# A change to a kernel

A Trainium2 kernel in Tile for eight cores. Each change is traced through the code before it is run; then its result is given, and at the end why.

## The inputs

From the reference program:

~~~python
D_MODEL = 1024
BATCH = 1
SEQ = 256
DEPTH = 1
N_MEM = 256
EPS = 1e-6
GLA_HEADS = 4
GLA_DK = D_MODEL // 16
GLA_DV = D_MODEL // 8
GLA_RANK = 16
GLA_GATE_NORMALIZER = 16.0
GLA_CHUNK = 64
MOBA_HEADS = 4
MOBA_DH = D_MODEL // 16
MOBA_BLOCK = 256
MOBA_TOPK = 3
MOBA_QBLOCK = 128
MEM_HEADS = 4
MEM_DH = D_MODEL // 16
GLA_QK_W = GLA_HEADS * GLA_DK
GLA_V_W = GLA_HEADS * GLA_DV
MOBA_W = MOBA_HEADS * MOBA_DH
MEM_W = MEM_HEADS * MEM_DH
D_MIX = GLA_V_W + MOBA_W + MEM_W
IN_SPLITS = (GLA_QK_W, GLA_QK_W, GLA_V_W, GLA_V_W, GLA_RANK, MOBA_W, MOBA_W, MOBA_W, MEM_W)
D_IN = sum(IN_SPLITS)
N_GROUPS = 4
EXPERTS_PER_GROUP = 8
N_EXPERTS = N_GROUPS * EXPERTS_PER_GROUP
MOE_TOPK = 2
MOE_FF = D_MODEL // 2
MOE_BLOCK = 128
kernel_name = 'hymba_gla_moba_mem_hmoe_layer'
_drawn_inputs = setup_float32
def setup_float32(seed: int = 0) -> dict:
    key = jax.random.key(0)
    ks = jax.random.split(key, 24)
    L = DEPTH
    def nrm(k, shape, fan_in):
        return jax.random.normal(k, shape, jnp.float32) * fan_in ** -0.5
    def gain(k, shape):
        return 1.0 + 0.02 * jax.random.normal(k, shape, jnp.float32)
    return {
        'x': jax.random.normal(ks[0], (BATCH, SEQ, D_MODEL), jnp.float32),
        'mem': jax.random.normal(ks[1], (BATCH, N_MEM, D_MODEL), jnp.float32),
        'attn_norm_g': gain(ks[2], (L, D_MODEL)),
        'mem_norm_g': gain(ks[3], (L, D_MODEL)),
        'w_in': nrm(ks[4], (L, D_MODEL, D_IN), D_MODEL),
        'w_gla_gk': nrm(ks[5], (L, GLA_RANK, GLA_QK_W), GLA_RANK),
        'b_gla_gk': 0.1 * jax.random.normal(ks[6], (L, GLA_QK_W), jnp.float32),
        'gla_out_norm_g': gain(ks[7], (L, GLA_DV)),
        'moba_q_norm_g': gain(ks[8], (L, MOBA_DH)),
        'moba_k_norm_g': gain(ks[9], (L, MOBA_DH)),
        'w_mem_kv': nrm(ks[10], (L, D_MODEL, 2 * MEM_W), D_MODEL),
        'mem_q_norm_g': gain(ks[11], (L, MEM_DH)),
        'mem_k_norm_g': gain(ks[12], (L, MEM_DH)),
        'w_out': nrm(ks[13], (L, D_MIX, D_MODEL), D_MIX),
        'ffn_norm_g': gain(ks[14], (L, D_MODEL)),
        'w_router_group': nrm(ks[15], (L, D_MODEL, N_GROUPS), D_MODEL),
        'b_router_group': 0.01 * jax.random.normal(ks[16], (L, N_GROUPS), jnp.float32),
        'w_router_expert': nrm(ks[17], (L, N_GROUPS, D_MODEL, EXPERTS_PER_GROUP), D_MODEL),
        'b_router_expert': 0.01 * jax.random.normal(ks[18], (L, N_GROUPS, EXPERTS_PER_GROUP), jnp.float32),
        'w_gate': nrm(ks[19], (L, N_EXPERTS, D_MODEL, MOE_FF), D_MODEL),
        'w_up': nrm(ks[20], (L, N_EXPERTS, D_MODEL, MOE_FF), D_MODEL),
        'w_down': nrm(ks[21], (L, N_EXPERTS, MOE_FF, D_MODEL), MOE_FF),
    }
def setup_float32(seed=0):
    import zlib
    import numpy as np
    out = dict(_drawn_inputs(seed))
    spreads = {}
    factors = {'mem_norm_g': 8.0,
     'gla_out_norm_g': 25.131,
     'moba_q_norm_g': 29.929,
     'moba_k_norm_g': 29.432,
     'mem_q_norm_g': 8.0,
     'mem_k_norm_g': 8.0,
     'b_router_group': 62.178,
     'b_router_expert': 25.006,
     'b_gla_gk': 2.903,
     'ffn_norm_g': 8.0}
    for name, (base, spread) in spreads.items():
        noise = np.random.default_rng([zlib.crc32(name.encode()), seed]).standard_normal(out[name].shape)
        drawn = base * np.exp(spread * noise) if base else spread * noise
        out[name] = jnp.asarray(drawn.astype(out[name].dtype))
    for name, factor in factors.items():
        out[name] = (out[name] * factor).astype(out[name].dtype)
    return out
def setup_inputs():
    return {k: jnp.asarray(v).astype(jnp.bfloat16) for k, v in setup_float32(0).items()}
~~~

## The kernel

This version passes the check below. Parts that the changes do not touch are left out, as marked.

~~~python
import numpy as np
import concourse.bass as bass
from concourse import mybir
F32 = mybir.dt.float32
BF = mybir.dt.bfloat16
U8 = mybir.dt.uint8
ALU = mybir.AluOpType
ACT = mybir.ActivationFunctionType
AX = mybir.AxisListType
EPS = 1e-6
NEG = -1.0e30
G8 = [list(range(8))]
CAP = 32
CAP = 32
ORDERED = {mybir.EngineType.PE, mybir.EngineType.Activation, mybir.EngineType.DVE, mybir.EngineType.Pool}
CAP = 32
def input_shard_spec():
    ax = ("core_a", "core_b", "hbm")
    return {
        "w_gate": (None, ax),
        "w_up": (None, ax),
        "w_down": (None, ax),
    }
def kernel(tc, ins, outs):
    nc = tc.nc
    V, S, P, T = nc.vector, nc.scalar, nc.gpsimd, nc.tensor
# ... lines 27 to 29 left out
    NS = mybir.DependencyInfo(mybir.DependencyClass.NoSync, mybir.DependencyReason.DATA)
    SY = mybir.DependencyInfo(mybir.DependencyClass.Sync, mybir.DependencyReason.DATA)
    def behind(later, earlier):
        tc.add_manual_dep(later.ins, earlier.ins.name, NS, reason="order")
    with tc.sbuf_pool(name="sb", bufs=1) as sb, tc.psum_pool(name="pp", bufs=8) as pp:
        def ps(shape, dt=F32, name="ps"):
            return pp.tile(shape, dt, name=name, tag="bank")
        cur = [sb]
        def st(shape, dt, name):
            return cur[0].tile(shape, dt, name=name, tag=name)
        def flat(a):
            return a.rearrange("p a b -> p (a b)")
        pro = tc.manual_schedule(engines=ORDERED)
# ... lines 43 to 45 left out
        S.dma_start(out=x_sb[:, 0], in_=ins["x"][0, 0:128])
# ... lines 47 to 82 left out
        ident = st([128, 128], F32, "ident")
        P.memset(ident[:], 0.0)
        P.affine_select(out=ident[:], in_=ident[:], pattern=[[-1, 128]], compare_op=ALU.not_equal, fill=1.0, base=0, channel_multiplier=1)
        dps = ps([128, 512], F32, "dps")
        def warm(n, o):
            for _ in range(n):
                T.matmul(o, lhsT=dum[:, 0:128], rhs=dum[:, 0:o.shape[1]], start=True, stop=True)
        warm(3, dps[:])
        def gains(src, name):
            gp_ = ps([128, 8], BF, "gtp")
            T.transpose(gp_[:], src[:], identb[0:8, 0:8])
            g = st([128, 8], F32, name)
            V.tensor_copy(g[:], gp_[:])
            return g
        def rsqrt(o, v, scale, name):
            ln = st(list(v.shape), F32, name + "_ln")
            S.activation(ln[:], v, ACT.Ln, bias=epst[0:v.shape[0], 0:1], scale=scale)
            S.activation(o, ln[:], ACT.Exp, scale=-0.5)
# ... lines 101 to 103 left out
            def __init__(self, src, name):
                self.src = src
                self.hi = [st([128, 256], BF, name + "h%d" % k) for k in range(8)]
                self.lo = [st([128, 256], BF, name + "l%d" % k) for k in range(8)]
                self.tp = [ps([128, 2, 256], BF, "tp") for b in range(4)]
            def ev(self, k):
                g, tp = self.gT[:, k:k + 1], self.tp[k // 2][:, k % 2]
                S.activation(self.hi[k][:], tp, ACT.Copy, scale=g)
                V.scalar_tensor_tensor(self.lo[k][:], tp, g, self.hi[k][:], ALU.mult, ALU.subtract)
            def tr(self, k, t):
                T.transpose(self.tp[k // 2][:, k % 2, 128 * t:128 * t + 128], self.src[:, t, 128 * k:128 * k + 128], identb[:])
        EVEN, ODD = (0, 2, 4, 6), (1, 3, 5, 7)
        xsh = st([128, 2, 2, 64], BF, "xsh")
        xs8 = st([128, 2, 128], BF, "xs8")
        x8T = st([128, 256], BF, "x8T")
# ... lines 119 to 152 left out
        def x_copies():
            for t in range(2):
                P.tensor_copy(xsh[:, t, 0], x_sb[:, t, bass.ds(pid * 64, 64)])
                P.tensor_copy(xsh[:, t, 1].rearrange("p (s j) -> p s j", s=2), x_sb[:, t, 512:1024].rearrange("p (s c) -> p s c", s=2)[:, :, bass.ds(pid * 32, 32)])
                P.tensor_copy(xs8[:, t], x_sb[:, t].rearrange("p (d k) -> p d k", k=8)[:, :, bass.ds(pid, 1)].rearrange("p d o -> p (d o)"))
# ... lines 158 to 161 left out
        def late_small():
            P.dma_start(out=gh_b[:, 0], in_=ins["ffn_norm_g"][0, bass.ds(pid * 64, 64)].partition_broadcast(128))
            for q in range(2):
                P.dma_start(out=gh_b[:, 1, 32 * q:32 * q + 32], in_=ins["ffn_norm_g"][0, bass.ds(pid * 32 + (512 + 256 * q), 32)].partition_broadcast(128))
            P.dma_start(out=brb[:, 0:4], in_=ins["b_router_group"][0].partition_broadcast(128))
            P.dma_start(out=brb[:, 4:36], in_=ins["b_router_expert"][0].rearrange("g e -> (g e)").partition_broadcast(128))
        def w_in(c0, n):
            return ins["w_in"][0, :, bass.ds(c0, n)].rearrange("(k p) c -> p k c", p=128)
        def proj_T(pt, W, nt, k):
            for i, a in enumerate((nt.hi, nt.lo)):
                T.matmul(pt, lhsT=W[:, k], rhs=a[k][:], start=(k == 0 and i == 0), stop=(k == 7 and i == 1))
        def proj_tok(pt, W, nt, t):
            for k in range(8):
                for i, a in enumerate((nt.hi, nt.lo)):
                    T.matmul(pt, lhsT=a[k][:, 128 * t:128 * t + 128], rhs=W[:, k], start=(k == 0 and i == 0), stop=(k == 7 and i == 1))
        class Router:
            def load(self):
                self.wrg = st([128, 8, 4], BF, "wrg")
                self.wre = st([128, 4, 64], BF, "wre")
                self.gf = st([128, 8], BF, "gf")
                P.dma_start(out=self.wrg[:], in_=ins["w_router_group"][0].rearrange("(p k) g -> p k g", k=8))
                P.dma_start(out=self.wre[:], in_=ins["w_router_expert"][0].rearrange("g (p k) e -> p g (k e)", k=8))
                P.dma_start(out=self.gf[:], in_=ins["ffn_norm_g"][0].rearrange("(p k) -> p k", k=8))
# ... lines 185 to 198 left out
            def fold_pe(self, wor):
                wv8 = wor[:].rearrange("p (d k) -> p d k", k=8)
                for k in range(8):
                    T.transpose(self.wtp[:, k], wv8[:, :, k], identb[:])
            def fold_ev(self, evac):
                self.wt = st([128, 8, 128], BF, "wt")
                if evac:
                    evac(self.wt[:], self.wtp[:])
            def combine(self, wcp):
                self.combine_pe(wcp)
                self.combine_ev(wcp)
            def combine_pe(self, wcp):
                for k in range(8):
                    for i, w in enumerate((self.wrh, self.wrl)):
                        T.matmul(wcp[:], lhsT=self.wt[:, k], rhs=w[:, k], start=(k == 0 and i == 0), stop=(k == 7 and i == 1))
            def combine_ev(self, wcp):
                self.wc = st([128, 36], F32, "wc")
                V.tensor_copy(self.wc[:], wcp[:])
            def logits(self, mx):
                lgp = ps([128, 2, 36], F32, "lgp")
                for t in range(2):
                    tt = slice(128 * t, 128 * t + 128)
                    for i in range(2):
                        T.matmul(lgp[:, t], lhsT=x8T[:, tt], rhs=self.own[i][:], start=i == 0, stop=False)
                    T.matmul(lgp[:, t], lhsT=mx[:, tt], rhs=self.wc[:], start=False, stop=True)
                V.tensor_copy(msgl[:], lgp[:])
        def out_proj(mb, wor):
            m5 = msg1[:].rearrange("p r (t b j) -> p r t b j", t=2, b=2)
            for t in range(2):
                for b in range(2):
                    po = ps([128, 512], F32, "po")
                    T.matmul(po[:], lhsT=mb[:, 128 * t:128 * t + 128], rhs=wor[:, 512 * b:512 * b + 512], start=True, stop=True)
                    if b:
                        V.tensor_copy(m5[:, :, t, 1].rearrange("p r (s j) -> p s r j", s=2), po[:].rearrange("p (s r j) -> p s r j", s=2, r=8))
                    else:
                        S.copy(m5[:, :, t, 0], po[:].rearrange("p (r j) -> p r j", r=8))
        chain = [None]
        def after(d):
            if chain[0] is not None:
                tc.add_manual_dep(d.ins, chain[0].name, NS, reason="order")
            chain[0] = d.ins
            return d
        bulk = []
        def load(o, i):
            d = after(nc.sync.dma_start(out=o, in_=i))
            n = 3 if 10 <= len(bulk) < 26 else 5
            if len(bulk) >= 5:
                tc.add_manual_dep(d.ins, bulk[-n].ins.name, SY, reason="throttle")
            bulk.append(d)
        def early_bulk():
            for o, i in pieces[1:3]:
                nc.sync.dma_start(out=o, in_=i)
        with tc.If(pid < 4) as cmp, tc.sbuf_pool(name="arm_a", bufs=1) as cur[0], tc.manual_schedule(engines=ORDERED):
# ... lines 252 to 258 left out
            gob = st([128, 1], BF, "gob")
            rt = Router()
            nc.sync.dma_start(out=wlr[:, :, 0:16], in_=ins["w_in"][0, :, 1536:1552].rearrange("(k p) c -> p k c", p=128))
            nc.sync.dma_start(out=wqk[:, :, 0:64], in_=w_in(h * 64, 64))
# ... lines 263 to 275 left out
            D = st([128, 2, 128], F32, "D")
            for t in range(2):
                P.tensor_scalar(D[:, t], ident[:], rsx[:, t:t + 1], None, ALU.mult)
            P.dma_start(out=gob[:], in_=ins["gla_out_norm_g"][0].unsqueeze(1))
            sgn = st([128, 1], F32, "sgn")
# ... lines 281 to 291 left out
            P.memset(am[:], 0.0)
            rt.load()
            x_copies()
            gobf = st([128, 1], F32, "gobf")
            P.tensor_copy(gobf[:], gob[:])
            rt.prep()
            late_small()
            qkp = ps([128, 256], F32, "qkp")
# ... lines 300 to 302 left out
            zp = ps([128, 256], F32, "zp")
            vp = [ps([128, 128], F32, "vp") for t in range(2)]
            rp = ps([128, 256], F32, "rp")
            def lr(ks):
                for i, a in enumerate((nt.hi, nt.lo)):
                    for g, k in enumerate(ks):
                        T.matmul(lrp[32 * g:32 * g + 32], lhsT=wlr[:, k], rhs=a[k][:], start=(ks == EVEN and i == 0), stop=(ks == ODD and i == 1), tile_position=(0, 32 * g))
            lr(EVEN)
            for k in EVEN:
                proj_T(qkp[:], wqk, nt, k)
            T.matmul(rsbp[:], lhsT=onesf[:, 0:128], rhs=flat(D[:]), start=True, stop=True)
            T.matmul(gkp[:, 0:2], lhsT=rep[:].rearrange("p a b -> p (a b)"), rhs=wgk_b[:].unsqueeze(1).to_broadcast([16, 2, 64]), start=True, stop=True)
            T.matmul(gkp[:, 2, 0:1], lhsT=rep2[:].rearrange("p a b -> p (a b)"), rhs=bgk_b[:], start=True, stop=True)
            rsb = st([128, 256], F32, "rsb")
            S.copy(rsb[:], rsbp[:])
            lr(ODD)
            wgk = st([128, 128], F32, "wgk")
# ... lines 320 to 331 left out
            ze = st([128, 256], F32, "ze")
            S.activation(za[:], zp[:], ACT.Abs, bias=bgk[:, 0:1])
            V.tensor_scalar(zm[:], zp[:], bgk[:, 0:1], 0.0, ALU.add, ALU.min)
            S.activation(ze[:], za[:], ACT.Exp, scale=-1.0)
            S.activation(ze[:], ze[:], ACT.Ln, bias=1.0)
            qks = st([128, 2, 128], F32, "qks")
            V.tensor_tensor(flat(qks[:]), qkp[:], rsb[:], ALU.mult)
            for k in range(8):
                proj_T(rp[:], wrr, nt, k)
            for t in range(2):
                proj_tok(vp[t][:], wv, nt, t)
            cum = st([128, 2, 128], F32, "cum")
            V.tensor_tensor_scan(flat(cum[:]), zm[:], ze[:], 0.0, ALU.add, ALU.subtract)
            cb = st([128, 2], F32, "cb")
            V.tensor_scalar(cb[:], cum[:, :, 63], sgn[:, 0:1], -1.0, ALU.mult, ALU.mult)
            V.tensor_scalar(cb[:], cb[:], lnq[:, 0:1], None, ALU.add)
            fx = st([64, 1], F32, "fx")
            V.tensor_tensor(fx[:], cum[0:64, 1, 63:64], cum[0:64, 0, 63:64], ALU.subtract)
# ... lines 350 to 352 left out
            for t in range(2):
                S.activation(e12[:, t], cum[:, t], ACT.Exp, scale=sgn[:, 0:1], bias=cb[:, t:t + 1])
            ki = st([64, 2, 128], F32, "ki")
            qd = st([64, 2, 128], F32, "qd")
            V.tensor_tensor(flat(ki[:]), flat(qks[64:128]), flat(e12[64:128]), ALU.mult)
            V.tensor_tensor(flat(qd[:]), flat(qks[0:64]), flat(e12[0:64]), ALU.mult)
            S.activation(fx[:], fx[:], ACT.Exp, scale=1.0 / 16)
            v = st([128, 2, 128], F32, "v")
            for t in range(2):
                S.activation(v[:, t], vp[t][:], ACT.Copy, scale=rsx[:, t:t + 1])
            sg = st([128, 256], F32, "sg")
            x8p = ps([128, 256], BF, "x8p")
            for t in range(2):
                T.transpose(x8p[:, 128 * t:128 * t + 128], xs8[:, t], identb[:])
            rt.wtp = ps([128, 8, 128], BF, "wtp")
            rt.fold_pe(wor)
            ktp = ps([128, 64], F32, "ktp")
            apm = ps([128, 2, 128], F32, "apm")
# ... lines 371 to 374 left out
            wcp_w = ps([128, 512], F32, "wcp_w")
            T.transpose(ktp[:], ki[:, 0], ident[0:64, 0:64])
            for t in range(2):
                T.matmul(apm[:, t], lhsT=ki[:, t], rhs=qd[:, t], start=True, stop=True)
            kt = st([128, 64], F32, "kt")
            S.copy(kt[:], ktp[:])
            S.activation(sg[:], rps[:], ACT.Exp, scale=-1.0)
            V.copy_predicated(am[:], mask[:], apm[:])
            T.matmul(sp[:], lhsT=kt[:], rhs=v[:, 0], start=True, stop=True)
            sst = st([64, 128], F32, "sst")
            S.activation(sst[:], sp[:], ACT.Copy, scale=fx[:, 0:1])
            S.activation(sg[:], sg[:], ACT.Ln, bias=1.0)
            S.activation(sg[:], sg[:], ACT.Exp, scale=-1.0)
            T.matmul(op[:, 0:128], lhsT=v[:, 0], rhs=am[:, 0], start=True, stop=True)
            T.matmul(op[:, 128:256], lhsT=v[:, 1], rhs=am[:, 1], start=True, stop=False)
# ... lines 390 to 397 left out
            rsqrt(ors[:], osp[:], 1.0 / 128, "ors")
            S.copy(x8T[:], x8p[:])
            rt.fold_ev(S.copy)
            mx = st([128, 256], F32, "mx")
            mb = st([128, 256], BF, "mb")
            V.tensor_tensor(mb[:], osg[:], ors[:], ALU.mult)
            P.tensor_tensor(mx[:], osg[:], ors[:], ALU.mult)
            out_proj(mb, wor)
            rt.combine(wcp)
            rt.logits(mx)
            warm(14, wcp_w[:])
        with cmp.Else(), tc.sbuf_pool(name="arm_b", bufs=1) as cur[0], tc.manual_schedule(engines=ORDERED):
            h = pid % 4
# ... lines 411 to 415 left out
            wor = st([128, 1024], BF, "wor")
            rt = Router()
            for o, c0 in ((wq2[:, :, 0:64], 1552), (wq2[:, :, 64:128], 2320)):
                nc.sync.dma_start(out=o, in_=w_in(h * 64 + c0, 64))
# ... lines 420 to 424 left out
            for i in range(2):
                nc.sync.dma_start(out=wmm[:, :, 64 - 64 * i:128 - 64 * i], in_=ins["w_mem_kv"][0, :, bass.ds(h * 64 + 256 * i, 64)].rearrange("(k p) c -> p k c", p=128))
            for i in range(2):
                nc.sync.dma_start(out=wor[64 * i:64 * i + 64], in_=ins["w_out"][0, bass.ds(h * 64 + 512 + 256 * i, 64)])
            early_bulk()
            bd = st([128, 128], F32, "bd")
            P.memset(bd[:], 0.0)
            P.memset(bd[0:64, 0:64], 1.0)
            P.memset(bd[64:128, 64:128], 1.0)
            onec = st([128, 64], BF, "onec")
            P.memset(onec[:], 1.0)
            sm = st([128, 384], F32, "sm")
            dist = sm[:, 0:256]
            P.iota(dist, pattern=[[-1, 256]], base=128, channel_multiplier=1, allow_small_or_imprecise_dtypes=True)
            gq4 = st([128, 2], BF, "gq4")
            for j, pair in enumerate((("moba_q_norm_g", "mem_q_norm_g"), ("moba_k_norm_g", "mem_k_norm_g"))):
                for i, n in enumerate(pair):
                    P.dma_start(out=gq4[64 * i:64 * i + 64, j:j + 1], in_=ins[n][0].unsqueeze(1))
            slope = st([128, 1], F32, "slope")
            P.dma_start(out=slope[:], in_=slope_tab[bass.ds(h, 1)].rearrange("a p c -> p (a c)"))
            epx = st([128, 2], F32, "epx")
            epm = st([128, 2], F32, "epm")
            rsm = st([128, 2], F32, "rsm")
            mss = st([128, 3], F32, "mss")
            V.tensor_scalar(epx[:], ssx[:, 0:2], EPS / 1024, EPS * EPS, ALU.mult, ALU.add)
            Dx = st([128, 2, 128], BF, "Dx")
            Dm = st([128, 2, 128], BF, "Dm")
            for t in range(2):
                P.tensor_scalar(Dx[:, t], ident[:], epx[:, t:t + 1], 64.0, ALU.mult, ALU.mult)
            x_copies()
            rt.load()
            gqf = st([128, 2], F32, "gqf")
            gqk = st([128, 1], F32, "gqk")
            P.tensor_copy(gqf[:], gq4[:])
            P.tensor_tensor(gqk[:], gqf[:, 0:1], gqf[:, 1:2], ALU.mult)
            P.tensor_scalar(gqk[:], gqk[:], 0.125, None, ALU.mult)
            bias = st([128, 384], F32, "bias")
            P.tensor_scalar(dist, dist, slope[:, 0:1], -1.0, ALU.mult, ALU.mult)
            qT = st([128, 256], F32, "qT")
            kT = st([128, 256], F32, "kT")
            mkT = st([128, 256], F32, "mkT")
            vT = st([128, 256], F32, "vT")
            q2 = ps([128, 256], F32, "q2")
            kv = ps([128, 256], F32, "kv")
            gtm = ps([128, 8], BF, "gtm")
            nrp = ps([128, 260], F32, "nrp")
            nm = NT(mem_sb, "m")
            mkv = ps([128, 256], F32, "mkv")
            s1 = ps([128, 384], F32, "s1")
            x8p = ps([128, 256], BF, "x8p")
            s2 = [ps([128, 256], F32, "s2")]
            rt.wtp = ps([128, 8, 128], BF, "wtp")
            s2.append(ps([128, 256], F32, "s2"))
            vp = [ps([128, 2, 64], F32, "vp") for i in range(2)]
            sqq = st([128, 256], F32, "sqq")
            ksq = st([128, 256], F32, "ksq")
            rq = st([128, 2, 2], F32, "rq")
            for k in EVEN:
                proj_T(q2[:], wq2, nt, k)
            T.transpose(gtm[:], gsm[:], identb[0:8, 0:8])
            nm.gT = st([128, 8], F32, "gm_")
            S.copy(nm.gT[:], gtm[:])
            for k in EVEN:
                for t in range(2):
                    nm.tr(k, t)
                    nm.tr(k + 1, t)
            for k in ODD:
                proj_T(q2[:], wq2, nt, k)
            for k in range(8):
                proj_T(kv[:], wkv, nt, k)
            for k in EVEN + ODD:
                nm.ev(k)
            wpx = ps([128, 512], F32, "wpx")
            wcp = ps([128, 36], F32, "wcp")
            vs = st([128, 2, 2, 64], F32, "vs")
            segs = [(sm[:, 0:128], 128, None), (sm[:, 128:384], 256, None), (s2[0][:], 256, rq[:, 0, 1:2]), (s2[1][:], 256, rq[:, 1, 1:2])]
            nms = [st([128, 1], F32, "nm%d" % i) for i in range(4)]
            P.affine_select(out=bias[:, 128:384], in_=dist, pattern=[[-1, 256]], compare_op=ALU.is_ge, fill=NEG, base=128, channel_multiplier=1)
            P.tensor_copy(bias[:, 0:128], bias[:, 256:384])
            rt.prep()
            late_small()
            S.activation(junk[:], mem_sb[:, 0], ACT.Square, accum_out=mss[:, 0:1])
            V.scalar_tensor_tensor(junk2[:, 0:512], mem_sb[:, 1, 0:512], 1.0, mem_sb[:, 1, 0:512], ALU.mult, ALU.mult, accum_out=mss[:, 1:2])
            T.matmul(nrp[0:64, 0:256], lhsT=onec[:], rhs=flat(Dx[:]), start=True, stop=False)
            S.activation(ksq[0:64], kv[0:64], ACT.Square)
            S.activation(junk[:, 512:1024], mem_sb[:, 1, 512:1024], ACT.Square, accum_out=mss[:, 2:3])
            for k in EVEN:
                proj_T(mkv[:], wmm, nm, k)
            T.matmul(nrp[0:64, 0:256], lhsT=bd[0:64, 0:64], rhs=ksq[0:64], start=False, stop=True)
            S.activation(sqq[:], q2[:], ACT.Square)
            S.copy(vT[64:128], kv[64:128])
            V.tensor_tensor(mss[:, 1:2], mss[:, 1:2], mss[:, 2:3], ALU.add)
            V.tensor_scalar(epm[:], mss[:, 0:2], EPS / 1024, EPS * EPS, ALU.mult, ALU.add)
            for t in range(2):
                V.tensor_scalar(Dm[:, t], ident[:], epm[:, t:t + 1], 64.0, ALU.mult, ALU.mult)
            V.tensor_scalar(qT[:], q2[:], gqk[:, 0:1], None, ALU.mult)
            S.activation(ksq[0:64], nrp[0:64, 0:256], ACT.Ln, scale=1.0 / 64)
            S.activation(ksq[0:64], ksq[0:64], ACT.Exp, scale=-0.5)
            V.tensor_tensor(kT[0:64], kv[0:64], ksq[0:64], ALU.mult)
            for k in ODD:
                proj_T(mkv[:], wmm, nm, k)
            S.activation(ksq[64:128], mkv[64:128], ACT.Square)
            S.copy(vT[0:64], mkv[0:64])
            for t in range(2):
                T.matmul(nrp[:, 256 + 2 * t:258 + 2 * t], lhsT=sqq[:, 128 * t:128 * t + 128], rhs=bd[:].rearrange("p (a b) -> p a b", b=64)[:, :, 0], start=True, stop=True)
            for t in range(2):
                T.transpose(vp[0][:, t], vT[64:128, 128 * t:128 * t + 128], ident[64:128, 64:128])
            T.matmul(nrp[64:128, 0:256], lhsT=onec[:], rhs=flat(Dm[:]), start=True, stop=False, tile_position=(0, 64))
            T.matmul(nrp[64:128, 0:256], lhsT=bd[64:128, 64:128], rhs=ksq[64:128], start=False, stop=True)
            T.matmul(s1[:, 0:128], lhsT=qT[0:64, 0:128], rhs=kT[0:64, 0:128], start=True, stop=True)
            T.matmul(s1[:, 128:384], lhsT=qT[0:64, 128:256], rhs=kT[0:64, 0:256], start=True, stop=True)
            for t in range(2):
                S.activation(vs[:, 0, t], vp[0][:, t], ACT.Copy, scale=rsx[:, t:t + 1])
            for t in range(2):
                S.activation(rq[:, t], nrp[:, 256 + 2 * t:258 + 2 * t], ACT.Ln, bias=epx[:, t:t + 1], scale=1.0 / 64)
            S.activation(flat(rq[:]), flat(rq[:]), ACT.Exp, scale=-0.5)
            S.activation(ksq[64:128], nrp[64:128, 0:256], ACT.Ln, scale=1.0 / 64)
            S.activation(ksq[64:128], ksq[64:128], ACT.Exp, scale=-0.5)
            rsqrt(rsm[:], mss[:, 0:2], 1.0 / 1024, "rsm")
            for t in range(2):
                T.transpose(vp[1][:, t], vT[0:64, 128 * t:128 * t + 128], ident[0:64, 0:64])
            rt.fold_pe(wor)
            for t in range(2):
                T.transpose(x8p[:, 128 * t:128 * t + 128], xs8[:, t], identb[:])
            warm(3, wpx[:])
            V.scalar_tensor_tensor(sm[:, 0:128], s1[:, 0:128], rq[:, 0, 0:1], bias[:, 0:128], ALU.mult, ALU.add)
            V.scalar_tensor_tensor(sm[:, 128:384], s1[:, 128:384], rq[:, 1, 0:1], bias[:, 128:384], ALU.mult, ALU.add)
            V.tensor_reduce(nms[0][:], segs[0][0], AX.X, ALU.max, negate=True)
            V.tensor_tensor(mkT[64:128], mkv[64:128], ksq[64:128], ALU.mult)
            for t in range(2):
                T.matmul(s2[t][:], lhsT=qT[64:128, 128 * t:128 * t + 128], rhs=mkT[64:128, 0:256], start=True, stop=True)
            prs, dens = [], []
            for i, (src, n, sc) in enumerate(segs):
                dens.append(st([128, 1], F32, "den%d" % i))
                prs.append(st([128, n], F32, "pr%d" % i))
            def soft_a(i):
                src, n, sc = segs[i]
                if i:
                    V.tensor_reduce(nms[i][:], src, AX.X, ALU.max, negate=True)
                if sc is None:
                    S.activation(prs[i][:], src, ACT.Exp, bias=nms[i][:, 0:1], accum_out=dens[i][:])
                else:
                    V.tensor_scalar(nms[i][:], nms[i][:], sc, None, ALU.mult)
                    S.activation(prs[i][:], src, ACT.Exp, bias=nms[i][:, 0:1], scale=sc, accum_out=dens[i][:])
            def soft_b(i):
                V.reciprocal(dens[i][:], dens[i][:])
                V.tensor_scalar(prs[i][:], prs[i][:], dens[i][:, 0:1], None, ALU.mult)
            pts = [ps([128, 384 if i == 0 else 256], F32, "pt") for i in range(3)]
            pTs = [st([128, 384 if i == 0 else 256], F32, "pTs%d" % i) for i in range(3)]
            oT = ps([128, 256], F32, "oT")
            oT2 = ps([128, 256], F32, "oT2")
            mb = st([128, 256], BF, "mb")
            mx = st([128, 256], F32, "mx")
            warm(3, wpx[:])
            soft_a(0)
            soft_a(1)
            soft_b(0)
            soft_a(2)
            soft_b(1)
            for t in range(2):
                S.activation(vs[:, 1, t], vp[1][:, t], ACT.Copy, scale=rsm[:, t:t + 1])
            soft_a(3)
            soft_b(2)
            soft_b(3)
            T.transpose(pts[0][:, 0:128], prs[0][:], ident[:])
            for j in range(2):
                T.transpose(pts[0][:, 128 + 128 * j:256 + 128 * j], prs[1][:, 128 * j:128 * j + 128], ident[:])
            S.copy(pTs[0][:], pts[0][:])
            for j in range(2):
                T.transpose(pts[1][:, 128 * j:128 * j + 128], prs[2][:, 128 * j:128 * j + 128], ident[:])
            S.copy(pTs[1][:], pts[1][:])
            T.matmul(oT[0:64, 0:128], lhsT=vs[:, 0, 0], rhs=pTs[0][:, 0:128], start=True, stop=True)
            for j in range(2):
                T.matmul(oT[0:64, 128:256], lhsT=vs[:, 0, j], rhs=pTs[0][:, 128 + 128 * j:256 + 128 * j], start=j == 0, stop=j == 1)
            S.copy(mb[0:64], oT[0:64])
            V.tensor_copy(mx[0:64], oT[0:64])
            for j in range(2):
                T.transpose(pts[2][:, 128 * j:128 * j + 128], prs[3][:, 128 * j:128 * j + 128], ident[:])
            V.tensor_copy(pTs[2][:], pts[2][:])
            for i in range(2):
                for j in range(2):
                    T.matmul(oT2[64:128, 128 * i:128 * i + 128], lhsT=vs[:, 1, j], rhs=pTs[1 + i][:, 128 * j:128 * j + 128], start=j == 0, stop=j == 1)
            warm(2, wpx[:])
            S.copy(mb[64:128], oT2[64:128])
            V.tensor_copy(mx[64:128], oT2[64:128])
            rt.fold_ev(None)
            out_proj(mb, wor)
            S.copy(x8T[:], x8p[:])
            S.copy(rt.wt[:], rt.wtp[:])
            rt.combine(wcp)
            rt.logits(mx)
        cur[0] = sb
        chain[0] = cmp.cond_inst
        for o, i in pieces[3:]:
            load(o, i)
        BLOCKS = ((0, 0, 64), (512, 64, 32), (768, 96, 32))
        main = tc.manual_schedule(engines=ORDERED - {mybir.EngineType.Pool})
        main.__enter__()
        all1 = st([128, 8, 256], BF, "all1")
        with tc.collective(replica_groups=G8, shared_outs=[all1[:]], sems=1, stream="a") as cc:
            (recv,) = cc.sems
            cc.remote_dma_broadcast_einops(all1[:], msg1[:], remote_sem=recv, rearrange="R p S f -> S p R f")
            cc.wait_inc(recv, 16, acquire=[all1[:]])
        alll = st([128, 8, 72], F32, "alll")
        with tc.collective(replica_groups=G8, shared_outs=[alll[:]], sems=1, stream="l") as cc:
            (recv,) = cc.sems
            cc.remote_dma_broadcast_einops(alll[:], flat(msgl[:]), remote_sem=recv, repeat="R p f -> S p R f")
            cc.wait_inc(recv, 16, acquire=[alll[:]])
        wps = ps([128, 512], F32, "wps")
        warm(4, wps[:])
        xp = [ps([128, 128], F32, "xp") for t in range(2)]
        for t in range(2):
            T.matmul(xp[t][:], lhsT=identb[:], rhs=xsh[:, t].rearrange("p b j -> p (b j)"), start=True, stop=False)
            for r in range(8):
                T.matmul(xp[t][:], lhsT=identb[:], rhs=all1[:, r, 128 * t:128 * t + 128], start=False, stop=r == 7)
        warm(14, wps[:])
        msg2 = st([128, 16, 8, 2], BF, "msg2")
        ssf = st([128, 2], F32, "ssf")
        sj = st([128, 128], F32, "sj")
        xn = st([128, 2, 128], F32, "xn")
        for t in range(2):
            V.tensor_tensor(msg2[:, :, 0:4, t], xp[t][:, 0:64].rearrange("p (c i) -> p c i", i=4), gh_b[:, 0].rearrange("p (c i) -> p c i", i=4), ALU.mult)
            V.tensor_tensor(msg2[:, :, 4:8, t].rearrange("p c (s i) -> p s c i", s=2), xp[t][:, 64:128].rearrange("p (s c i) -> p s c i", s=2, i=2), gh_b[:, 1].rearrange("p (s c i) -> p s c i", s=2, i=2), ALU.mult)
            S.activation(sj[:], xp[t][:], ACT.Square, accum_out=ssf[:, t:t + 1])
        for t in range(2):
            S.copy(xn[:, t], xp[t][:])
        all2 = st([128, 8, 256], BF, "all2")
        alls = st([128, 8, 2], F32, "alls")
        with tc.collective(replica_groups=G8, shared_outs=[all2[:], alls[:]], sems=2, stream="b") as cc:
            ra, rb = cc.sems
            cc.remote_dma_broadcast_einops(all2[:], msg2[:].rearrange("p c k t -> p (c k t)"), remote_sem=ra, repeat="R p f -> S p R f")
            cc.remote_dma_broadcast_einops(alls[:], ssf[:], remote_sem=rb, repeat="R p f -> S p R f")
            cc.wait_inc(rb, 16, acquire=[alls[:]])
            cc.wait_inc(ra, 16, acquire=[all2[:]])
        red = st([128, 2, 36], F32, "red")
        V.tensor_reduce(flat(red[:]), alll[:].rearrange("p r c -> p c r"), AX.X, ALU.add)
        ss2 = st([128, 2], F32, "ss2")
        V.tensor_reduce(ss2[:], alls[:].rearrange("p r c -> p c r"), AX.X, ALU.add)
        rs2 = st([128, 2], F32, "rs2")
        rsqrt(rs2[:], ss2[:], 1.0 / 1024, "rs2")
        for i in range(6):
            T.matmul(wps[:], lhsT=all2[:, i, 0:128], rhs=dum[:], start=True, stop=True)
        L = st([128, 2, 36], F32, "L")
        for t in range(2):
            V.scalar_tensor_tensor(L[:, t], red[:, t], rs2[:, t:t + 1], brb[:], ALU.mult, ALU.add)
        def bc(a, n):
            return a.unsqueeze(2).to_broadcast([128, 2, n])
        mg = st([128, 2], F32, "mg")
        V.tensor_reduce(mg[:], L[:, :, 0:4], AX.X, ALU.max)
        gm = st([128, 2, 4], F32, "gm")
        V.tensor_tensor(gm[:], L[:, :, 0:4], bc(mg[:], 4), ALU.is_lt)
        lem = st([128, 2, 32], F32, "lem")
        lem4 = lem[:].rearrange("p t (g e) -> p t g e", g=4)
        for t in range(2):
            V.scalar_tensor_tensor(lem4[:, t], gm[:, t].unsqueeze(2).to_broadcast([128, 4, 8]), NEG, L[:, t, 4:36].rearrange("p (g e) -> p g e", g=4), ALU.mult, ALU.add)
        m8 = st([128, 2, 8], F32, "m8")
        sel = st([128, 2, 32], BF, "sel")
        for t in range(2):
            V.max(m8[:, t], lem[:, t])
        V.tensor_tensor(sel[:], lem[:], m8[:, :, 1:2].to_broadcast([128, 2, 32]), ALU.is_ge)
        cp = ps([128, 2, 32], F32, "cp")
        T.matmul(cp[:, 0], lhsT=trib[:], rhs=sel[:, 0], start=True, stop=True)
        T.matmul(cp[:, 1], lhsT=onesb[:], rhs=sel[:, 0], start=True, stop=False)
        T.matmul(cp[:, 1], lhsT=trib[:], rhs=sel[:, 1], start=False, stop=True)
        warm(2, wps[:])
        eg = st([128, 2, 4], F32, "eg")
        sg2 = st([128, 2], F32, "sg2")
        V.tensor_tensor(eg[:], L[:, :, 0:4], bc(mg[:], 4), ALU.subtract)
        S.activation(eg[:], eg[:], ACT.Exp)
        lo4 = st([128, 2, 5], F32, "lo4")
        V.tensor_tensor(lo4[:, :, 0:4], lem[:, :, bass.ds(pid * 4, 4)], m8[:, :, 0:1].to_broadcast([128, 2, 4]), ALU.subtract)
        V.tensor_tensor(lo4[:, :, 4:5], m8[:, :, 1:2], m8[:, :, 0:1], ALU.subtract)
        ex = st([128, 2, 5], F32, "ex")
        S.activation(ex[:], lo4[:], ACT.Exp)
        S.preload_act_table_set("silu_and_others")
        pxo = st([128, 2, 4], F32, "pxo")
        V.scalar_tensor_tensor(pxo[:], sel[:, :, bass.ds(pid * 4, 4)], 1000.0, cp[:, :, bass.ds(pid * 4, 4)], ALU.mult, ALU.add)
        pk = [st([128, 4, 32], BF, "pk%d" % t) for t in range(2)]
        for t in range(2):
            V.tensor_tensor(pk[t][:], pxo[:, t].unsqueeze(2).to_broadcast([128, 4, 32]), iot[:].unsqueeze(1).to_broadcast([128, 4, 32]), ALU.is_equal)
        px = st([128, 2, 32], F32, "px")
        V.scalar_tensor_tensor(flat(px[:]), flat(sel[:]), 1000.0, flat(cp[:]), ALU.mult, ALU.add)
        V.tensor_reduce(sg2[:], eg[:], AX.X, ALU.add)
        ww = st([128, 2, 1], F32, "ww")
        V.scalar_tensor_tensor(ww[:], ex[:, :, 4:5], 1.0, sg2[:].unsqueeze(2), ALU.add, ALU.mult)
        V.reciprocal(ww[:], ww[:])
        gv = st([128, 2, 5], F32, "gv")
# ... lines 712 to 716 left out
        def hk(t, k):
            return all2[:].rearrange("p r f -> p (r f)").rearrange("p (m k t) -> p m k t", k=8, t=2)[:, :, k, t]
        hs = [st([128, 4, 128], BF, "hs%d" % b) for b in range(2)]
        pkf = [a[:].rearrange("p e c -> p (e c)") for a in pk]
        for b in range(2):
            gp = ps([128, 4, 128], F32, "gp")
            for k in range(4):
                for t in range(2):
                    T.matmul(gp[:, k], lhsT=hk(t, 4 * b + k), rhs=pkf[t], start=t == 0, stop=t == 1)
            (V.tensor_copy if b else S.copy)(hs[b][:], gp[:])
        slp = ps([128, 42], F32, "slp")
        for t in range(2):
# ... lines 729 to 733 left out
        rsl = st([128, 5], F32, "rsl")
        V.tensor_tensor(rsl[:], sl[:, 0:5], sl[:, 5:10], ALU.add)
        gj = st([128, 4], F32, "gj")
        gate = st([128, 1], F32, "gate")
        V.scalar_tensor_tensor(gj[:], rsl[:, 0:4], 1.0, bmask[:], ALU.mult, ALU.mult, accum_out=gate[:])
        mci = st([1, 1], mybir.dt.int32, "mci")
        V.tensor_reduce(mci[:], slp[0:1, 10:42], AX.X, ALU.max)
        gps = ps([128, 512], F32, "gps")
        ups = [ps([128, 256], F32, "ups") for q in range(2)]
        tpp = [ps([128, 4, 256], BF, "tpp") for b in range(2)]
        htp = ps([128, 4, 128], BF, "htp")
        def expand(w, pt, c0, n):
            for k in range(8):
                for e in range(4):
                    T.matmul(pt[32 * e:32 * e + 32], lhsT=hs[k // 4][:, k % 4, 32 * e:32 * e + 32], rhs=w[:, e, k, c0:c0 + n], start=k == 0, stop=k == 7, tile_position=(0, 32 * e))
        pka = [st([128, 32, 32], BF, "pka%d" % t) for t in range(2)]
        allp = [st([128, 4, 256], BF, "allp%d" % b) for b in range(2)]
# ... lines 751 to 754 left out
        for t in range(2):
            V.tensor_tensor(pka[t][:], px[:, t].unsqueeze(2).to_broadcast([128, 32, 32]), iot[:].unsqueeze(1).to_broadcast([128, 32, 32]), ALU.is_equal)
        S.activation(sil[:], gps[:], ACT.Silu, scale=rsl[:, 4:5])
        for q in range(2):
            cq = slice(256 * q, 256 * q + 256)
            expand(wu, ups[q], 256 * q, 256)
            V.scalar_tensor_tensor(hid[:, cq], ups[q][:], rsl[:, 4:5], sil[:, cq], ALU.mult, ALU.mult)
        def overflow(mc):
            acc = st([128, 2, 1024], F32, "acc")
            V.memset(acc[:], 0.0)
            with tc.For_i(CAP, mc, CAP):
                V.tensor_scalar(pxo[:], pxo[:], -float(CAP), None, ALU.add)
                with tc.For_i(0, 4, 1) as e:
                    qk_ = st([128, 2, 32], BF, "qk")
# ... lines 769 to 781 left out
                    r2 = st([32, 5], F32, "r2")
                    V.tensor_tensor(r2[:], s2_[:, 0:5], s2_[:, 5:10], ALU.add)
                    gt2 = st([32, 1], F32, "gt2")
                    V.tensor_copy(gt2[:], r2[:, bass.ds(e, 1)])
                    pq = [ps([32, 512], F32, "pq") for i in range(2)]
                    for w, pt in ((wg, pq[0]), (wu, pq[1])):
                        for k in range(8):
                            T.matmul(pt[:], lhsT=h2[:, k], rhs=w[:, bass.ds(e, 1), k].rearrange("p o f -> p (o f)"), start=k == 0, stop=k == 7)
                    si2 = st([32, 512], F32, "si2")
                    hd2 = st([32, 512], BF, "hd2")
                    S.activation(si2[:], pq[0][:], ACT.Silu, scale=r2[:, 4:5])
                    V.scalar_tensor_tensor(hd2[:], pq[1][:], r2[:, 4:5], si2[:], ALU.mult, ALU.mult)
                    tq = ps([128, 4, 32], BF, "tq")
# ... lines 795 to 804 left out
                    for b in range(2):
                        yq = ps([32, 512], F32, "yq")
                        for k in range(4):
                            T.matmul(yq[:], lhsT=hT2[:, k], rhs=wd[:, bass.ds(e, 1), k, 512 * b:512 * b + 512].rearrange("p o f -> p (o f)"), start=k == 0, stop=k == 3)
                        V.tensor_scalar(y2[:, 512 * b:512 * b + 512], yq[:], gt2[:, 0:1], None, ALU.mult)
                    for t in range(2):
                        for b in range(2):
                            aq = ps([128, 512], F32, "aq")
                            T.matmul(aq[:], lhsT=qT2[:, 128 * t:128 * t + 128], rhs=y2[:, 512 * b:512 * b + 512], start=True, stop=True)
                            V.tensor_tensor(acc[:, t, 512 * b:512 * b + 512], acc[:, t, 512 * b:512 * b + 512], aq[:], ALU.add)
            om = st([128, 8, 256], BF, "om")
            for t in range(2):
# ... lines 817 to 823 left out
            os_ = st([128, 256], F32, "os_")
            V.tensor_reduce(os_[:], oa[:].rearrange("p r c -> p c r"), AX.X, ALU.add)
            V.tensor_tensor(xn[:].rearrange("p t c -> p (t c)"), xn[:].rearrange("p t c -> p (t c)"), os_[:], ALU.add)
        with tc.If(mc > CAP), tc.sbuf_pool(name="over", bufs=1) as cur[0]:
            overflow(mc)
        cur[0] = sb
        def place_T(b):
            for rr_ in range(4):
                r = 4 * b + rr_
                for t in range(2):
                    T.transpose(tpp[b][:, rr_, 128 * t:128 * t + 128], pka[t][:, 4 * r:4 * r + 4].rearrange("p e c -> p (e c)"), identb[:])
# ... lines 835 to 838 left out
        for b in range(2):
            place_T(b)
            S.copy(allp[b][:], tpp[b][:])
        all3 = st([128, 2, 1024], BF, "all3")
        yb = [st([128, 8, w], BF, "yb%d" % c0) for c0, o0, w in BLOCKS]
# ... lines 844 to 849 left out
        def down(b, es):
            c0, o0, w = BLOCKS[b]
            for k in range(4):
                for q in range(2):
                    cq = c0 + 4 * w * q
                    for e in es:
                        first.append(T.matmul(yp[b][q][32 * e:32 * e + 32], lhsT=hT[:, k, 32 * e:32 * e + 32], rhs=wd[:, e, k, cq:cq + 4 * w], start=k == 0, stop=k == 3, tile_position=(0, 32 * e)))
        def send(b):
            S.activation(flat(yb[b][:, 0:4]), yp[b][0][:], ACT.Copy, scale=gate[:, 0:1])
            V.tensor_scalar(flat(yb[b][:, 4:8]), yp[b][1][:], gate[:, 0:1], None, ALU.mult)
            with tc.collective(replica_groups=G8, shared_outs=[yr[b][:]], sems=1, stream="d%d" % b) as cc:
                (recv,) = cc.sems
                if b == 0:
                    tc.add_manual_dep(cc.rebase().ins, first[0].ins.name, SY, reason="after the branch")
                cc.remote_dma_broadcast_einops(yr[b][:], yb[b][:], remote_sem=recv, rearrange="R p S f -> S p R f")
                cc.wait_inc(recv, 16, acquire=[yr[b][:]])
        def final(b):
            c0, o0, w = BLOCKS[b]
            for t in range(2):
                for r in range(8):
                    T.matmul(fp[b][:, t], lhsT=allp[r // 4][:, r % 4, 128 * t:128 * t + 128], rhs=yr[b][:, r], start=r == 0, stop=r == 7)
            V.tensor_tensor(m3[b][:], fp[b][:], xn[:, :, o0:o0 + w], ALU.add)
            dst = all3[:, :, c0:c0 + 8 * w]
            with tc.collective(replica_groups=G8, shared_outs=[dst], sems=1, stream="e%d" % b) as cc:
                (recv,) = cc.sems
                cc.remote_dma_broadcast_einops(dst.rearrange("p t (r c) -> p t r c", r=8), m3[b][:], remote_sem=recv, repeat="R p t c -> S p t R c")
                cc.wait_inc(recv, 16, acquire=[dst])
            nc.sync.dma_start(out=out[0, :, c0:c0 + 8 * w].rearrange("(t p) c -> p t c", p=128), in_=dst)
# ... lines 878 to 891 left out
~~~

## The check

Each version is built for the chip and then run in the instruction-level simulator with its race detector on. The run must end, and the outputs must be finite and agree with the reference within bounds. A version can fail by a data race, a semaphore race, a deadlock, NaN or inf, wrong values, a read of memory that it has not written, or a refusal by the build. The simulator fills memory that was never written with NaN and refuses most reads of bytes that still belong to an earlier tile. Tile gives a tile its slot at its first write; tiles of one tag take their slots in the order in which the code first writes them, while other ready work may be reordered; a deadlock over slots is found when the kernel is built.

## Change 1, to the kernel above

~~~diff
--- before.py
+++ after.py
@@ -467,10 +467,11 @@
             q2 = ps([128, 256], F32, "q2")
             kv = ps([128, 256], F32, "kv")
             gtm = ps([128, 8], BF, "gtm")
-            nrp = ps([128, 260], F32, "nrp")
+            nrp = ps([128, 256], F32, "nrp")
             nm = NT(mem_sb, "m")
             mkv = ps([128, 256], F32, "mkv")
-            s1 = ps([128, 384], F32, "s1")
+            rqp = ps([128, 4], F32, "rqp")
+            s1 = [ps([128, 128 + 128 * i], F32, "s1") for i in range(2)]
             x8p = ps([128, 256], BF, "x8p")
             s2 = [ps([128, 256], F32, "s2")]
             rt.wtp = ps([128, 8, 128], BF, "wtp")
@@ -524,35 +525,35 @@
             for k in ODD:
                 proj_T(mkv[:], wmm, nm, k)
             S.activation(ksq[64:128], mkv[64:128], ACT.Square)
+            for t in range(2):
+                S.activation(rq[:, t], rqp[:, 2 * t:2 * t + 2], ACT.Ln, bias=epx[:, t:t + 1], scale=1.0 / 64)
+            S.activation(flat(rq[:]), flat(rq[:]), ACT.Exp, scale=-0.5)
             S.copy(vT[0:64], mkv[0:64])
             for t in range(2):
-                T.matmul(nrp[:, 256 + 2 * t:258 + 2 * t], lhsT=sqq[:, 128 * t:128 * t + 128], rhs=bd[:].rearrange("p (a b) -> p a b", b=64)[:, :, 0], start=True, stop=True)
+                T.matmul(rqp[:, 2 * t:2 * t + 2], lhsT=sqq[:, 128 * t:128 * t + 128], rhs=bd[:].rearrange("p (a b) -> p a b", b=64)[:, :, 0], start=True, stop=True)
             for t in range(2):
                 T.transpose(vp[0][:, t], vT[64:128, 128 * t:128 * t + 128], ident[64:128, 64:128])
             T.matmul(nrp[64:128, 0:256], lhsT=onec[:], rhs=flat(Dm[:]), start=True, stop=False, tile_position=(0, 64))
             T.matmul(nrp[64:128, 0:256], lhsT=bd[64:128, 64:128], rhs=ksq[64:128], start=False, stop=True)
-            T.matmul(s1[:, 0:128], lhsT=qT[0:64, 0:128], rhs=kT[0:64, 0:128], start=True, stop=True)
-            T.matmul(s1[:, 128:384], lhsT=qT[0:64, 128:256], rhs=kT[0:64, 0:256], start=True, stop=True)
+            T.matmul(s1[0][:], lhsT=qT[0:64, 0:128], rhs=kT[0:64, 0:128], start=True, stop=True)
+            T.matmul(s1[1][:], lhsT=qT[0:64, 128:256], rhs=kT[0:64, 0:256], start=True, stop=True)
             for t in range(2):
                 S.activation(vs[:, 0, t], vp[0][:, t], ACT.Copy, scale=rsx[:, t:t + 1])
-            for t in range(2):
-                S.activation(rq[:, t], nrp[:, 256 + 2 * t:258 + 2 * t], ACT.Ln, bias=epx[:, t:t + 1], scale=1.0 / 64)
-            S.activation(flat(rq[:]), flat(rq[:]), ACT.Exp, scale=-0.5)
             S.activation(ksq[64:128], nrp[64:128, 0:256], ACT.Ln, scale=1.0 / 64)
             S.activation(ksq[64:128], ksq[64:128], ACT.Exp, scale=-0.5)
             rsqrt(rsm[:], mss[:, 0:2], 1.0 / 1024, "rsm")
             for t in range(2):
                 T.transpose(vp[1][:, t], vT[0:64, 128 * t:128 * t + 128], ident[0:64, 0:64])
+            V.scalar_tensor_tensor(sm[:, 0:128], s1[0][:], rq[:, 0, 0:1], bias[:, 0:128], ALU.mult, ALU.add)
+            V.tensor_tensor(mkT[64:128], mkv[64:128], ksq[64:128], ALU.mult)
+            V.scalar_tensor_tensor(sm[:, 128:384], s1[1][:], rq[:, 1, 0:1], bias[:, 128:384], ALU.mult, ALU.add)
+            V.tensor_reduce(nms[0][:], segs[0][0], AX.X, ALU.max, negate=True)
+            for t in range(2):
+                T.matmul(s2[t][:], lhsT=qT[64:128, 128 * t:128 * t + 128], rhs=mkT[64:128, 0:256], start=True, stop=True)
             rt.fold_pe(wor)
             for t in range(2):
                 T.transpose(x8p[:, 128 * t:128 * t + 128], xs8[:, t], identb[:])
             warm(3, wpx[:])
-            V.scalar_tensor_tensor(sm[:, 0:128], s1[:, 0:128], rq[:, 0, 0:1], bias[:, 0:128], ALU.mult, ALU.add)
-            V.scalar_tensor_tensor(sm[:, 128:384], s1[:, 128:384], rq[:, 1, 0:1], bias[:, 128:384], ALU.mult, ALU.add)
-            V.tensor_reduce(nms[0][:], segs[0][0], AX.X, ALU.max, negate=True)
-            V.tensor_tensor(mkT[64:128], mkv[64:128], ksq[64:128], ALU.mult)
-            for t in range(2):
-                T.matmul(s2[t][:], lhsT=qT[64:128, 128 * t:128 * t + 128], rhs=mkT[64:128, 0:256], start=True, stop=True)
             prs, dens = [], []
             for i, (src, n, sc) in enumerate(segs):
                 dens.append(st([128, 1], F32, "den%d" % i))
@@ -572,19 +573,19 @@
             pts = [ps([128, 384 if i == 0 else 256], F32, "pt") for i in range(3)]
             pTs = [st([128, 384 if i == 0 else 256], F32, "pTs%d" % i) for i in range(3)]
             oT = ps([128, 256], F32, "oT")
-            oT2 = ps([128, 256], F32, "oT2")
+            oT2 = [ps([128, 128], F32, "oT2") for i in range(2)]
             mb = st([128, 256], BF, "mb")
             mx = st([128, 256], F32, "mx")
-            warm(3, wpx[:])
+            rt.fold_ev(None)
             soft_a(0)
             soft_a(1)
+            soft_a(2)
+            soft_a(3)
             soft_b(0)
-            soft_a(2)
             soft_b(1)
+            soft_b(2)
             for t in range(2):
                 S.activation(vs[:, 1, t], vp[1][:, t], ACT.Copy, scale=rsm[:, t:t + 1])
-            soft_a(3)
-            soft_b(2)
             soft_b(3)
             T.transpose(pts[0][:, 0:128], prs[0][:], ident[:])
             for j in range(2):
@@ -593,23 +594,23 @@
             for j in range(2):
                 T.transpose(pts[1][:, 128 * j:128 * j + 128], prs[2][:, 128 * j:128 * j + 128], ident[:])
             S.copy(pTs[1][:], pts[1][:])
+            for j in range(2):
+                T.transpose(pts[2][:, 128 * j:128 * j + 128], prs[3][:, 128 * j:128 * j + 128], ident[:])
+            V.tensor_copy(pTs[2][:], pts[2][:])
             T.matmul(oT[0:64, 0:128], lhsT=vs[:, 0, 0], rhs=pTs[0][:, 0:128], start=True, stop=True)
             for j in range(2):
                 T.matmul(oT[0:64, 128:256], lhsT=vs[:, 0, j], rhs=pTs[0][:, 128 + 128 * j:256 + 128 * j], start=j == 0, stop=j == 1)
+            S.copy(x8T[:], x8p[:])
             S.copy(mb[0:64], oT[0:64])
-            V.tensor_copy(mx[0:64], oT[0:64])
-            for j in range(2):
-                T.transpose(pts[2][:, 128 * j:128 * j + 128], prs[3][:, 128 * j:128 * j + 128], ident[:])
-            V.tensor_copy(pTs[2][:], pts[2][:])
             for i in range(2):
                 for j in range(2):
-                    T.matmul(oT2[64:128, 128 * i:128 * i + 128], lhsT=vs[:, 1, j], rhs=pTs[1 + i][:, 128 * j:128 * j + 128], start=j == 0, stop=j == 1)
-            warm(2, wpx[:])
-            S.copy(mb[64:128], oT2[64:128])
-            V.tensor_copy(mx[64:128], oT2[64:128])
-            rt.fold_ev(None)
+                    T.matmul(oT2[i][64:128], lhsT=vs[:, 1, j], rhs=pTs[1 + i][:, 128 * j:128 * j + 128], start=j == 0, stop=j == 1)
+            S.copy(mb[64:128, 0:128], oT2[0][64:128])
+            V.tensor_copy(mb[64:128, 128:256], oT2[1][64:128])
+            V.tensor_copy(mx[0:64], oT[0:64])
+            S.copy(mx[64:128, 0:128], oT2[0][64:128])
+            V.tensor_copy(mx[64:128, 128:256], oT2[1][64:128])
             out_proj(mb, wor)
-            S.copy(x8T[:], x8p[:])
             S.copy(rt.wt[:], rt.wtp[:])
             rt.combine(wcp)
             rt.logits(mx)
~~~

### Trace

1. Hunks, in order, all in the Else arm.
 - Hunk 1: `nrp` shrinks from 260 to 256 columns. A new PSUM tile `rqp` [128, 4] F32 appears. `s1` becomes a list of two tiles, [128,128] and [128,256]. All carry tag "bank", in a pool of 8 bufs.
 - Hunk 2a: the two `rq` Ln activations and the flat Exp move up, to just after `S.activation(ksq[64:128], mkv[64:128], ACT.Square)`. They now read `rqp`.
 - Hunk 2b: the two statistics matmuls write `rqp[:, 2 * t:2 * t + 2]`; the score matmuls write `s1[0]` and `s1[1]`.
 - Hunk 2c: the `sm`, `nms[0]`, `mkT` and `s2` instructions move before `rt.fold_pe(wor)`. `mkT` now stands between the two `sm` instructions.
 - Hunk 3: `oT2` becomes two [128,128] tiles; one `warm(3, wpx[:])` goes; `rt.fold_ev(None)` moves up; the soft_a and soft_b calls are reordered.
 - Hunk 4: the `pts[2]` transposes and copy move up, `x8T` moves up, the second `warm(2, ...)` goes, and the `mb` and `mx` copies are split per half.

2. The `rqp` accesses in code order, as traced:
 - a: `rqp = ps([128, 4], F32, "rqp")`, which writes nothing.
 - b: `S.activation(rq[:, t], rqp[:, 2 * t:2 * t + 2], ACT.Ln, ...)`, t = 0 reading columns 0-1 and t = 1 reading columns 2-3.
 - c: `S.activation(flat(rq[:]), flat(rq[:]), ACT.Exp, scale=-0.5)`.
 - d: `S.copy(vT[0:64], mkv[0:64])`.
 - e: `T.matmul(rqp[:, 2 * t:2 * t + 2], lhsT=sqq[...], ...)`, t = 0 and 1.
 The reads at b precede the only writes, at e. Is there any earlier writer under the name `rqp`? Between a and b, `nrp`, `mkv`, `kv`, `q2`, `gtm` and the `tp` tiles are written, never `rqp`. The name is new, so omitted lines before the declaration cannot write this tile.

3. Could the dependency tracking still place the matmuls at e ahead of the reads at b? Dependencies follow traced order. At b there is no earlier write, so b gets no read-after-write edge. At e the tracked relation is write-after-read: the matmul waits for b. The arm also runs under `tc.manual_schedule(engines=ORDERED)` with Activation listed, so b also stands before d and before the later `vs` copies in the ScalarE stream. No printed line reverses this.

4. What was the order before? The matmuls into `nrp[:, 256 + 2 * t:258 + 2 * t]` came first, then the vp[0] transposes, then `rq` from the same bytes. The removed read carried a wait on those matmuls. The moved read has none, because the writer now follows it. The break is in the data flow itself and does not depend on timing.

5. Which bytes does b see? `rqp` gets its slot at its first write, which is e. At b the tile owns no written bytes: whatever bank it is bound to holds either never-written data (NaN fill) or another tile's contents, such as an earlier `tp` or `gtm` bank. Either way it is a read of memory not written for this tile. If a finite value came back instead, `rq` would still be garbage: it scales `s1` into `sm`, and through `segs` it scales `s2[0]` and `s2[1]`. If the builder instead wanted a slot for b while e, which brings the slot, waits on b, the two would block each other at build.

6. Remaining hunk 2: are the shapes right? `s1[0]` is 128 columns for `qT[0:64, 0:128]` by `kT[0:64, 0:128]`. `s1[1]` is 256 columns by `kT[0:64, 0:256]`. Each fits a 2 KiB bank. The `sm` reads use 128 and 256 columns, matching `bias[:, 0:128]` and `bias[:, 128:384]`. `mkT` takes one PSUM input (`mkv`) and one SBUF input (`ksq`), within the one-PSUM-tensor limit that the Trainium skill's page on PSUM gives for VectorE. `ksq[64:128]` is finished by the Ln and Exp traced above it.

7. Does the extra tile count jam the 8 banks? Setting b aside, first writes run: nrp, mkv, rqp, vp[0], s1[0], s1[1], vp[1], s2[0], s2[1], wtp, x8p, wpx. `q2`, `kv` and the four `tp` banks have their last reads earlier (`qT`, `sqq`, `kT`, `vT`, `nm.ev`). The first eight, through s2[0], fill the pool. s2[1] then takes a bank freed by vp[0] (after the `vs[:, 0, t]` copies), nrp or rqp. wtp, x8p and wpx take those from nrp, mkv and the s1 pair once `sm` and `mkT` are read. None of these releases waits on a later TensorE instruction, so no cycle arises here.

8. Late tiles: pts[0], pts[1], pts[2], oT, oT2[0], oT2[1] beside wtp and x8p make eight. vp[1] is freed by the `vs[:, 1, t]` copies. s2 is freed once soft_a(2) and soft_a(3) have run, both traced before the pts transposes. wpx has no access after its one remaining `warm(3, wpx[:])`, so its bank is free. The `po` tiles follow the `pTs` copies, which free pts. The count closes.

9. Soft reorder: soft_a(i) writes prs[i] and dens[i], and for i = 1, 2 and 3 also nms[i]; soft_b(i) reads dens[i] and prs[i]. Each b call still follows its a call: a0 a1 a2 a3, then b0 b1 b2 and b3. `sc` for i = 2 and 3 is `rq[:, 0, 1:2]` and `rq[:, 1, 1:2]`, written (with bad data) before. Order is sound.

10. Hunk 4: `pTs[2]` is copied before the oT2 matmuls that read `pTs[1 + i]` for i = 0 and 1. oT2[i] is [128,128] with output at partitions 64-127 from a 64-column `vs[:, 1, j]`, accumulated over j = 0, 1 with start on j = 0. Both halves of `mb` rows 64-127 and of `mx` rows 64-127 get written (columns 0:128 and 128:256) before `out_proj(mb, wor)` and `rt.logits(mx)`. `x8T` is copied from x8p after its transposes and ahead of logits. `rt.fold_ev(None)` only creates `rt.wt`, since `evac` is None; `S.copy(rt.wt[:], rt.wtp[:])` still fills it before combine.

11. Weighing: everything except the `rq` move closes. The move is certain on every schedule in cores 4 to 7, which take the Else arm: two Ln activations read `rqp` before its only writers, and the printed edge runs the wrong way. The expected report is a read of memory never written, or still another tile's. A build-time slot deadlock is the second candidate, since the slot comes with a write that waits on the read. NaN further on would be a consequence of the same read. The forecast is G.

Verdict before the run: it reads memory that it has not written, or goes out of bounds (chance of passing: 2 in 100).

### Result

The version read memory that it had not written, or went out of bounds.

~~~text
concourse.bass_interp.WorkerFailure: Worker process crashed during simulation: 5 (exit code 1), 6 (exit code 1), 7 (exit code 1), 8 (exit code 1)
Worker 5 raised RuntimeError: Attempt to read data for psum tensor rqp_642 (id: 38) accessed memory that's potentially conflicting with
- tp_637 (line 36, id: 33)
(The other workers' errors are in this exception's `raised`, and on stderr.)
~~~

## Trying a fix

Steps 2 and 5 found this: `rqp_642` (id 38) is read before its matmuls, on bytes of `tp_637` (id 33), in workers 5 to 8, the Else arm. The repair needs the `rqp` matmuls traced first; lifting them keeps the early `rq`. No other printed PSUM read has this slip.

~~~diff
--- before.py
+++ after.py
@@ -527,9 +527,9 @@
             S.activation(ksq[64:128], mkv[64:128], ACT.Square)
             for t in range(2):
+                T.matmul(rqp[:, 2 * t:2 * t + 2], lhsT=sqq[:, 128 * t:128 * t + 128], rhs=bd[:].rearrange("p (a b) -> p a b", b=64)[:, :, 0], start=True, stop=True)
+            for t in range(2):
                 S.activation(rq[:, t], rqp[:, 2 * t:2 * t + 2], ACT.Ln, bias=epx[:, t:t + 1], scale=1.0 / 64)
             S.activation(flat(rq[:]), flat(rq[:]), ACT.Exp, scale=-0.5)
             S.copy(vT[0:64], mkv[0:64])
-            for t in range(2):
-                T.matmul(rqp[:, 2 * t:2 * t + 2], lhsT=sqq[:, 128 * t:128 * t + 128], rhs=bd[:].rearrange("p (a b) -> p a b", b=64)[:, :, 0], start=True, stop=True)
             for t in range(2):
                 T.transpose(vp[0][:, t], vT[64:128, 128 * t:128 * t + 128], ident[64:128, 64:128])
~~~

The two matmuls now fill all four `rqp` columns before the Ln reads, which therefore wait for them. Their inputs `sqq` and `bd` are written further up, and TensorE keeps its order of instructions, so the order of first writes in the bank tag stays the same. The remaining risk is a slot cycle or a fault in the split `s1` and `oT2` tiles that the crash hid; the bank count closes at eight, so that weighs little. Chance of passing: 88 in 100.

The patched version passed the check.

The run confirms that the patch cures the fault: with both matmuls traced first, the Ln waits for its data, and the rest of the change passes with it, though not on a chip, where nothing was run. It gives up no hunk; `rq` still stands ahead of `S.copy(vT[0:64], mkv[0:64])`. Moving the `rq` lines down behind the matmuls, ahead of the `vs` copies, would also restore the order (not run).

## Why change 1 failed

The rule that decides the case comes from the code's order: Tile takes dependencies as traced, so the writer of a tile must be traced before its reader. In the kernel before the change, the matmuls into `nrp[:, 256 + 2 * t:258 + 2 * t]` stood before the Ln, which therefore waited for them.

A chip would be harmed too: by the code's order ScalarE would take old bank contents into `rq`, which scales the scores (not run).

The trace in hindsight. The forecast was right. Steps 2 to 5 decided it and hold. Step 5 left open NaN fill, another tile's data or a slot deadlock; the message settles it as a conflict with a `tp` tile, and since the simulator ran, the build found no deadlock. The patched version passed with the other hunks in place, which bears out the outcome of steps 6 to 10: no second fault showed, and the bank counts raised no refusal.

To carry over. When a change moves a read of a tile to an earlier place, or gives a result a new tile, find the writers of the bytes that are read and check that they stand before the read in code order.
